# A change to a kernel

A Trainium2 kernel in raw Bass. Each change is traced through the code before it is run; then its result is given, and at the end why.

## The inputs

From the reference program:

~~~python
D_MODEL = 1024
BATCH = 1
SEQ = 1024
DEPTH = 1
N_META = 16
GRID_W = 64
BRANCH_W = D_MODEL // 2
D_MIX = 3 * BRANCH_W
NORM_EPS = 1e-6
NA_HD = 64
NA_HEADS = BRANCH_W // NA_HD
WIN_R = 8
WIN_C = 16
GLA_HEADS = 4
GLA_DV = BRANCH_W // GLA_HEADS
GLA_DK = GLA_DV // 2
GLA_KW = GLA_HEADS * GLA_DK
GLA_LR = 16
GLA_NORMALIZER = 16.0
GLA_CHUNK = 64
GLA_NORM_EPS = 1e-5
RW_N = 64
RW_HEADS = BRANCH_W // RW_N
RW_W_LORA = 64
RW_A_LORA = 64
RW_V_LORA = 32
RW_GN_EPS = 64e-5
CONV_W = 3
NA_COLS = 4 * BRANCH_W
GLA_COLS = 2 * GLA_KW + 2 * BRANCH_W + 2 * GLA_LR
RW_SHIFT_COLS = 3 * BRANCH_W + 2 * RW_W_LORA + 2 * RW_A_LORA
RW_COLS = RW_SHIFT_COLS + BRANCH_W
P_IN = NA_COLS + GLA_COLS + RW_COLS
_first_inputs = first_inputs
_narrow_inputs = first_inputs
DEPTH_2 = 2
N_MIXERS = 2
HEAD_DIM = 64
N_Q_HEADS = D_MODEL // HEAD_DIM
N_KV_HEADS = N_Q_HEADS // 4
GQA_GROUP = N_Q_HEADS // N_KV_HEADS
WINDOW = 128
BLOCK = 128
ROT_DIM = HEAD_DIM // 4
ROPE_THETA = 500000.0
def setup_inputs(seed=0):
    out = dict(first_inputs(seed))
    for name, value in second_inputs(seed + 1).items():
        if name != "x":
            out[name + "_2"] = value
    return out
def setup_inputs(seed=0):
    import zlib
    import numpy as np
    out = dict(_drawn_inputs(seed))
    spreads = {}
    factors = {'attn_sink_2': 64.0, 'lru_b_rgate_2': 55.421, 'lru_b_igate_2': 33.595}
    for name, (base, spread) in spreads.items():
        noise = np.random.default_rng([zlib.crc32(name.encode()), seed]).standard_normal(out[name].shape)
        drawn = base * np.exp(spread * noise) if base else spread * noise
        out[name] = __import__('jax').numpy.asarray(drawn.astype(out[name].dtype))
    for name, factor in factors.items():
        out[name] = (out[name] * factor).astype(out[name].dtype)
    return out
~~~

## The kernel

This version passes the check below. Parts that the changes do not touch are left out, as marked.

~~~python
from contextlib import ExitStack, contextmanager
import numpy as np
import concourse.bass as bass
from concourse import mybir
F32 = mybir.dt.float32
I32 = mybir.dt.int32
U32 = mybir.dt.uint32
ALU = mybir.AluOpType
ACT = mybir.ActivationFunctionType
AX = mybir.AxisListType
P = 128
D = 1024
# ... lines 13 to 27 left out
HALF = (slice(0, 64), slice(64, 128))
# ... lines 29 to 43 left out
        self.sem, self.n = sem, 0
    def up(self, by=1):
        self.n += by
        return self.sem, by
# ... lines 48 to 65 left out
    def sem(self, name):
        t = Tally(self.ctx.enter_context(self.nc.semaphore(f"{name}_{self.number}")))
        self.tallies.append(t)
        return t
# ... lines 70 to 87 left out
        st = Stage(k, sb, ctx)
# ... lines 89 to 219 left out
def attention_branch(k, c, ps, io, hnT, mix, sb):
    nc = k.nc
    with stage(k, sb) as st:
# ... lines 223 to 261 left out
        V, K, Q, G = range(4)
# ... lines 263 to 417 left out
        def fill_tensor(pe, t, part):
# ... lines 419 to 426 left out
            elif lo < 48:
# ... lines 428 to 491 left out
        def span_scalar(ac, kind, p, j):
# ... lines 493 to 501 left out
            elif kind == K:
# ... lines 503 to 663 left out
def gla_branch(k, c, ps, io, hnT, mix, sb):
    nc = k.nc
    with stage(k, sb) as st:
# ... lines 667 to 670 left out
        gd, up = st.sb("gla_gd", [48, COLS]), st.sb("gla_up", [48, 2 * P])
# ... lines 672 to 1060 left out
        def chain_vector(ve, p):
            ve.wait_ge(*decayed.now())
            for i in range(NC - 1):
                for d, old, new in ((0, 1 + i, 2 + i), (1, NC - i, NC - 1 - i)):
                    if i:
                        ve.wait_ge(chain.sem, 30 * p + 2 * i + d - 1)
                    ve.scalar_tensor_tensor(S[d][:, new, :], S[d][:, old, :], dec[p][d][:, old:old + 1], S[d][:, new, :],
                                            ALU.mult, ALU.add).then_inc(*chain.up())
# ... lines 1069 to 1091 left out
        def vector(ve):
# ... lines 1093 to 1112 left out
            chain_vector(ve, 0)
# ... lines 1114 to 1135 left out
            chain_vector(ve, 1)
# ... lines 1137 to 1149 left out
def rwkv_branch(k, c, ps, io, hnT, mix, sb):
    nc = k.nc
    with stage(k, sb) as st:
        PAIRS, GROUPS, FULL = 4, 5, 4
        wb, ahead = k.first + [st.sb("w_block2", [P, KD, P])], [t.now() for t in k.first_in]
        full = lambda name, n=COLS: st.sb("rw_" + name, [P, n])
        r, v, twd, ad = full("r"), full("v"), full("decay_in"), full("alpha_in")
        KB = [st.sb(f"rw_kb{d}", [P, NC + 1, P]) for d in range(2)]
        SLOTS = NC + 1 + FULL
        ar = st.sb("rw_ar", [P, 2, SLOTS, P])
        AR, ar_eye = ([ar[:, 1 - d, s, :] for d in range(2)] for s in (slice(0, NC + 1), slice(NC + 1, SLOTS)))
        gate, bonus, y = full("gate", SEQ), full("bonus", SEQ), full("y", SEQ)
        LANE, ZEROS = 7680, FULL * CH
        work = [st.sb(f"rw_lane{u}", [P, LANE + ZEROS]) for u in range(2)]
        conv = st.sb("rw_conv_cols", [P, 3, 14])
        wup, aup = st.sb("rw_w_up", [P, BW]), st.sb("rw_a_up", [P, BW])
        w0, a0 = st.sb("rw_w0c", [P, 2, 4]), st.sb("rw_a0c", [P, 2, 4])
        vec = {n: st.sb(f"rw_{n}c", [P, 4]) for n in ("k_k", "k_a", "one_k_a", "r_k", "ln_g", "ln_b")}
        dec = [[st.sb(f"rw_dec{x}{d}", [P, NC + 1]) for d in range(2)] for x in range(2)]
        S, eps = st.sb("rw_state", [P, 2, CH]), st.sb("rw_eps", [P, 1])
        m_sc = [st.sb(f"rw_mask{d}", [P, P]) for d in range(2)]
        m_inv = [st.sb(f"rw_mask_inv{x}", [P, CH]) for x in range(2)]
        eye = st.sb("rw_eye", [P, CH])
        w3 = w_blocks(io["w_in"][0])
        s0 = slice(M0, COLS)
        g, small_in, small_done = st.sem("rw_setup"), st.sem("rw_small_in"), st.sem("rw_small_done")
        w_in = [st.sem(f"rw_w_in{i}") for i in range(3)]
        projected, copied, mixed_in, ranked, lora, tanhed = (st.sem(n) for n in (
            "projected", "raw_copied", "convolved", "low_rank", "lora", "tanhed"))
        padded, summed, excluded, grown, first_grown, ended, alpha_k, alpha_meta = (st.sem(n) for n in (
            "padded", "summed", "excluded", "grown", "first_grown", "ended", "alpha_k", "alpha_meta"))
        squared, totalled, capped, rooted, keyed, scaled_r, built = (st.sem(n) for n in (
            "squared", "totalled", "capped", "rooted", "keyed", "scaled_r", "kb_ar_built"))
        mixed_k, bonus_in, bonused, bonus_out, sig, gated = (st.sem(n) for n in (
            "mixed_k", "bonus_in", "bonus_summed", "bonus_out", "sigmoid", "gated"))
        scored, masked, p0_first, p0_made, inv_masked, eyed = (st.sem(n) for n in (
# ... lines 1186 to 1193 stand in the diff
        qp_made, ds_made, qp_ready, ds_ready = (st.sem(n) for n in ("qp_made", "ds_made", "qp_ready", "ds_ready"))
        stepped, state, y_added = st.sem("stepped"), st.sem("state"), st.sem("y_added")
        n_sum, n_cent, n_sq, n_var, n_root, n_chain, n_done = (st.sem(n) for n in (
            "gn_sum", "gn_centred", "gn_squared", "gn_var", "gn_root", "gn_chain", "gn_done"))
        mix_out = st.sem("mix_out")
        out_in, out_made, out_copied = st.sem("out_in"), st.sem("out_made"), st.sem("out_copied")
        class Lane:
            def __init__(self, G):
                t, n = work[G % 2], 1 if G % GROUPS == 0 else FULL
                self.G, self.n, self.p, self.q = G, n, G // GROUPS, G % GROUPS
                self.first = [0, 0] if self.q == 0 else [1 + FULL * (self.q - 1), 1 + NC - FULL * self.q]
                self.F = FULL * self.p + self.q - 1
                self.bank = ps[3 * (G % 2):3 * (G % 2) + 3]
                self.SC = t[:, 0:4 * n * P].rearrange("p (d h c t) -> p d h c t", d=2, h=2, t=P)
                self.KBT = t[:, 2048:2048 + 4 * n * CH].rearrange("p (h d c t) -> p h d c t", d=2, h=2, t=CH)
                self.VU = t[:, 3072:3072 + 4 * n * CH].rearrange("p (d h c t) -> p d h c t", d=2, h=2, t=CH)
                part = lambda i: t[:, 4096 + 512 * i:4096 + 512 * i + 2 * n * CH]
                tall = lambda i: part(i).rearrange("p (h c t) -> p h c t", h=2, t=CH)
                flat = lambda i: part(i).rearrange("p (d c t) -> p d c t", d=2, t=CH)
                self.M, self.MT = (tall(0), tall(1)), (None, tall(4), tall(5), tall(4), tall(5))
                self.TT, self.AKV, self.aT, self.W = tall(2), tall(3), tall(6), tall(0)
                self.Q, self.P1, self.ds = flat(4), flat(5), flat(3)
                self.part = part
            def tall(self, i):
                return self.bank[i][:, 0:2 * self.n * CH].rearrange("p (h c t) -> p h c t", h=2, t=CH)
            def flat(self, i):
                return self.bank[i][:, 0:2 * self.n * CH].rearrange("p (d c t) -> p d c t", d=2, t=CH)
            def wide(self, i):
                return self.bank[i][:, 0:self.n * P].rearrange("p (c x t) -> p c x t", x=2, t=CH)
            def r_and_kbt(self, rows, d, h, i):
                return beside(self.SC[rows, d, h, i, sr], 2048 + ((2 * h + d) * self.n + i) * CH - (((2 * d + h) * self.n + i) * P + CH))
            def tt_to_mt(self, e):
                return 512 * (0, 2, 3, 2, 3)[e]
            def tt_and_mt(self, rows, e, h, i):
                return beside(self.TT[rows, h, i, :], self.tt_to_mt(e))
            def akv_and_a(self, rows, h, i):
                return beside(self.AKV[rows, h, i, :], 3 * 512)
            def u_and_w(self, rows, d, h):
                return beside(self.VU[rows, d, h], 1024 - 2 * d * self.n * CH, 2)
            def units(self):
                return [(h, i) for i in range(self.n) for h in range(2)]
            def cols(self, d):
                return slice(self.first[d], self.first[d] + self.n)
        K_ = lambda d: HALF[d]
        B_ = lambda d: HALF[1 - d]
# ... lines 1239 to 1303 left out
        def group_gpsimd(gp, G):
            L = Lane(G)
            gp.wait_ge(masked.sem, 4 * G + 4)
            for d in range(2):
                gp.tensor_tensor(L.TT[B_(d)], L.SC[B_(d), d, :, :, sa],
                                 eye[B_(d), :].unsqueeze(1).unsqueeze(1).broadcast_to([CH, 2, L.n, CH]),
# ... lines 1310 to 1391 left out
        def r_tensor(pe, p, j, lo=0, hi=KD):
            if lo == 0:
                if p == 0:
                    pe.wait_ge(copied.sem, 4 + j)
                elif j == 0:
                    pe.wait_ge(qp_ready.sem, 2 * GROUPS * p - 1)
                elif j == 1:
# ... lines 1399 to 1434 left out
        def scores_tensor(pe, G, d):
            L = Lane(G)
            if d == 0:
# ... lines 1438 to 1441 left out
                elif L.q == 1:
# ... lines 1443 to 1452 left out
                                  AR[d][HALF[h], L.first[d] + i, :])
            x.then_inc(*scored.up())
        def powers_tensor(pe, G, second):
            L = Lane(G)
            if second:
                pe.wait_ge(p0_first.sem, G + 1)
            elif L.q >= 2:
                pe.wait_ge(qp_ready.sem, 2 * (G - 1))
            for i in range(L.n):
                for h, d in (((1, 0), (0, 1)) if second else ((0, 0), (1, 1))):
                    x = pe.matmul(L.tall(2)[B_(d), h, i, :], AR[d][HALF[h], L.first[d] + i, sa],
                                  KB[d][HALF[h], L.first[d] + i, slot_b(d)])
            x.then_inc(*(p0_made if second else p0_first).up())
        def a_tensor(pe, G):
            L = Lane(G)
            pe.wait_ge(inv_masked.sem, G + 1)
            for i in range(L.n):
                for d in range(2):
                    x = pe.matmul(L.tall(2)[B_(d), :, i, :], AR[d][:, L.first[d] + i, sa], c["ident"][:, :])
            x.then_inc(*a_turned.up())
        def kb_tensor(pe, G):
            L = Lane(G)
            pe.wait_ge(masked.sem, 4 * G + 4)
            for d in range(2):
                for i in range(L.n):
                    for h in range(2):
                        x = pe.transpose(L.flat(h)[:, d, i, :], KB[d][HALF[h], L.first[d] + i, :], c["ident"][HALF[h], HALF[h]])
            x.then_inc(*kb_turned.up())
        def v_turn_tensor(pe, G):
            L = Lane(G)
            pe.wait_ge(a_copied.sem, G + 1)
            for i in range(L.n):
                for d in range(2):
                    at = CH * (L.first[d] + i)
# ... lines 1487 to 1493 stand in the diff
            return L.M[e % 2][B_(d), h, i, :]
        def power_t(L, e, d, h, i):
            return m0_t(L, d, h, i) if e == 0 else L.MT[e][B_(d), h, i, :]
        def square_wait(pe, G, e):
            if e == 0:
                pe.wait_ge(inv_masked.sem, G + 1)
# ... lines 1500 to 1510 stand in the diff
                pe.wait_ge(akv_copied.sem, G + 1)
            else:
                pe.wait_ge(pair_ready.sem, 6 * G + 2 * (e - 2) + h + 1)
        def square_unit(pe, L, e, h, i, side):
            for d in range(2):
                x = pe.matmul(L.tall(0)[side(d), h, i, :], power_t(L, e, d, h, i), power(L, e, d, h, i))
            return x
        def square_t_unit(pe, L, e, h, i, side):
            for d in range(2):
                x = pe.matmul(L.tall(1)[side(d), h, i, :], power(L, e, d, h, i), power_t(L, e, d, h, i))
            return x
        def pair_unit(pe, L, e, h, i):
            for d in range(2):
                x = pe.matmul(L.wide(1 + h)[B_(d), i], power(L, e, d, h, i), L.tt_and_mt(B_(d), e, h, i))
            return x
        def inverse_unit(pe, L, e, h, i):
            for d in range(2):
                x = pe.matmul(L.tall(2)[B_(d), h, i, :], power(L, e, d, h, i), L.TT[B_(d), h, i, :])
            return x
        def level_zero_tensor(pe, G):
            L = Lane(G)
            square_wait(pe, G, 0)
            for h, i in L.units():
                x = square_unit(pe, L, 0, h, i, B_)
                y = square_t_unit(pe, L, 0, h, i, K_)
            x.then_inc(*m_made.up())
            y.then_inc(*mt_made.up())
        def first_square_tensor(pe, G):
            L = Lane(G)
            square_wait(pe, G, 1)
            for h, i in L.units():
                x = square_unit(pe, L, 1, h, i, B_)
            x.then_inc(*m_made.up())
        def level_tensor(pe, G, e):
            L = Lane(G)
            square_wait(pe, G, e)
            for h in range(2):
                pair_wait(pe, G, e, h)
                for i in range(L.n):
                    x = square_unit(pe, L, e, h, i, K_)
                    y = pair_unit(pe, L, e, h, i)
                if h == 1:
                    x.then_inc(*m_made.up())
# ... lines 1554 to 1562 left out
        def fourth_level_tensor(pe, G):
            L = Lane(G)
            square_wait(pe, G, 4)
            pe.wait_ge(pair_ready.sem, 6 * G + 6)
            for h, i in L.units():
                x = square_unit(pe, L, 4, h, i, K_)
                y = inverse_unit(pe, L, 4, h, i)
            x.then_inc(*m_made.up())
            y.then_inc(*tt_made.up())
# ... lines 1572 to 1578 left out
        def akv_unit(pe, L, h, i):
            for d in range(2):
                x = pe.matmul(L.tall(2)[B_(d), h, i, :], L.SC[K_(d), d, h, i, sa], L.VU[K_(d), d, h, i, :])
# ... lines 1582 to 1601 left out
        def uw_unit(pe, L, h, i):
            for d in range(2):
                x = pe.matmul(L.wide(h)[K_(d), i], L.TT[B_(d), h, i, :], L.akv_and_a(B_(d), h, i))
# ... lines 1605 to 1624 left out
        def qpd_tensor(pe, G):
# ... lines 1626 to 1628 left out
            for i in range(L.n):
                for d, h in ((0, 0), (1, 0), (0, 1), (1, 1)):
                    x = pe.matmul(L.wide(2 * d)[HALF[h], i], L.W[B_(d), h, i, :], L.r_and_kbt(B_(d), d, h, i))
# ... lines 1632 to 1650 left out
        def chain_tensor(pe, G, i):
            L = Lane(G)
            if i == 0:
                pe.wait_ge(qp_ready.sem, 2 * G + 2)
                pe.wait_ge(state.sem, states(G - 1, 3))
                pe.wait_ge(y_added.sem, 4 * L.F + 2)
            else:
                pe.wait_ge(state.sem, states(G, i - 1))
            at = (i, L.n - 1 - i)
            for d in range(2):
                for h in range(2):
                    pe.matmul(s_bank[HALF[h], d, :], L.P1[HALF[h], d, at[d], :], S[HALF[h], d, :])
                    x = pe.matmul(y_bank[HALF[1 - h], d, at[d], :], S[HALF[h], d, :], L.Q[HALF[h], d, at[d], :])
            x.then_inc(*stepped.up())
        def out_tensor(pe, first, last):
            for u in range(first, last):
# ... lines 1667 to 1671 left out
                elif u == 18:
# ... lines 1673 to 1676 left out
        def last_tensor(pe):
            G = GROUPS * PAIRS - 1
            level_tensor(pe, G, 3)
            chain_tensor(pe, G - 1, 0)
            out_tensor(pe, 0, 1)
            chain_tensor(pe, G - 1, 1)
            fourth_level_tensor(pe, G)
            chain_tensor(pe, G - 1, 2)
            out_tensor(pe, 1, 2)
            chain_tensor(pe, G - 1, 3)
# ... lines 1687 to 1693 left out
            for i in range(4):
                chain_tensor(pe, G, i)
# ... lines 1696 to 1702 left out
        def between_tensor(pe, p):
            G, old, new = GROUPS * p - 1, p > 0, p < PAIRS
            if old:
# ... lines 1706 to 1708 left out
                chain_tensor(pe, G - 1, 0)
                if new:
                    lora_tensor(pe, p, range(6, 12))
                chain_tensor(pe, G - 1, 1)
                fourth_level_tensor(pe, G)
                chain_tensor(pe, G - 1, 2)
            if new:
                k_tensor(pe, p, 0)
            if old:
                chain_tensor(pe, G - 1, 3)
# ... lines 1719 to 1727 left out
            elif new:
                lora_tensor(pe, p, range(12))
            for i in range(4):
# ... lines 1731 to 1733 left out
                if old:
                    chain_tensor(pe, G, i)
# ... lines 1736 to 1749 left out
        def tensor(pe):
            for i in range(2):
                block_tensor(pe, i, ps[3 * i:3 * i + 3], enumerate(SPANS))
            for p in range(PAIRS):
                between_tensor(pe, p)
                G = GROUPS * p
                scores_tensor(pe, G, 0)
                powers_tensor(pe, G, False)
                gate_tensor(pe, p, 6, 7)
                scores_tensor(pe, G, 1)
                powers_tensor(pe, G, True)
                gate_tensor(pe, p, 7, 8)
                a_tensor(pe, G)
                kb_tensor(pe, G)
                gate_tensor(pe, p, 8, 10)
                v_turn_tensor(pe, G)
                gate_tensor(pe, p, 10, 11)
                for q in range(GROUPS):
                    G = GROUPS * p + q
                    level_zero_tensor(pe, G)
                    if q:
                        last_level_and_akv_tensor(pe, G)
                        first_level_and_uw_tensor(pe, G)
                    else:
                        gate_tensor(pe, p, 11, 12)
                        akv_tensor(pe, G)
                        gate_tensor(pe, p, 12, 13)
                        first_level_tensor(pe, G)
                        gate_tensor(pe, p, 13, 15)
                    level_tensor(pe, G, 2)
                    if q:
                        qpd_tensor(pe, G - 1)
                    else:
                        gate_tensor(pe, p, 15, 16)
                    if q == GROUPS - 1:
                        break
                    level_tensor(pe, G, 3)
                    scores_tensor(pe, G + 1, 0)
# ... lines 1788 to 1805 stand in the diff
                ac.wait_ge(projected.sem, first + j + 1)
                ac.activation(raw[:, 1 + col:1 + col + n], bank[j][:, 0:n], ACT.Copy).then_inc(*counted.up())
        def lora_scalar(ac, p):
            bank, (sig0, _, sig1, _) = Lane(GROUPS * p).bank, temps(p)[0]
            for i in range(12):
                which, j, d = i // 6, i % 6 // 2, i % 2
                col, n = SPANS[j]
                ac.wait_ge(ranked.sem, 12 * p + i + 1)
                bias = (w0, a0)[which][:, d, p:p + 1]
                if which == 0:
                    ac.activation((sig0, sig1)[d][:, col:col + n], bank[i % 3][:, 0:n], ACT.Sigmoid, bias=bias).then_inc(*lora.up())
                elif j == 0:
                    ac.activation(KB[d][:, 0, slot_b(d)][:, M0:], bank[i % 3][:, 0:META], ACT.Sigmoid,
                                  bias=bias).then_inc(*alpha_meta.up())
                    ac.activation(KB[d][:, 1:1 + (n - META) // CH, slot_b(d)], by_chunk(bank[i % 3][:, META:n]), ACT.Sigmoid,
                                  bias=bias).then_inc(*lora.up())
                else:
                    ac.activation(KB[d][:, col // CH:(col + n) // CH, slot_b(d)], by_chunk(bank[i % 3][:, 0:n]), ACT.Sigmoid,
                                  bias=bias).then_inc(*lora.up())
        def grow_scalar(ac, p, d):
            excl, csum = temps(p)[0][2 * d:2 * d + 2]
            ac.wait_ge(summed.sem, 3 * p + 1 + 2 * d)
            ac.activation(KB[d][:, :, slot_k(d)], by_chunk(csum), ACT.Exp, scale=DECAY).then_inc(*grown.up())
            ends, out = by_chunk(csum), dec[p % 2][d]
            if d == 0:
                ac.activation(out[:, :], ends[:, :, CH - 1], ACT.Exp, scale=-DECAY).then_inc(*ended.up())
            else:
                ac.activation(out[:, 0:1], ends[:, 0:1, CH - 1], ACT.Exp, scale=-DECAY).then_inc(*ended.up())
                ac.activation(out[:, 1:], ends[:, 1:, 0], ACT.Exp, scale=-DECAY).then_inc(*ended.up())
        def alpha_scalar(ac, p, d):
            excl, col = temps(p)[0][2 * d], slice(p, p + 1)
            ac.wait_ge(excluded.sem, 2 * p + d + 1)
            ac.activation(AR[d][:, :, sa], by_chunk(excl), ACT.Exp, scale=-DECAY).then_inc(*first_grown.up())
            ac.wait_ge(first_grown.sem, 2 * p + d + 1)
            ac.wait_ge(lora.sem, 12 * p + 12)
            ac.wait_ge(alpha_meta.sem, 2 * p + 2)
            ac.activation(by_chunk(excl), KB[d][:, :, slot_b(d)], ACT.Identity, bias=vec["one_k_a"][:, col],
                          scale=vec["k_a"][:, col]).then_inc(*alpha_k.up())
        def m_scalar(ac, G, e):
            L = Lane(G)
            ac.wait_ge(m_made.sem, 5 * G + e)
# ... lines 1847 to 1858 stand in the diff
            ac.activation(L.aT, L.tall(2), ACT.Copy).then_inc(*a_copied.up())
            ac.wait_ge(kb_turned.sem, G + 1)
            for h in range(2):
                ac.activation(L.KBT[:, h], L.flat(h), ACT.Copy).then_inc(*kb_copied.up())
            ac.wait_ge(v_turned.sem, G + 1)
            for d in range(2):
                ac.activation(L.VU[K_(d), d], L.tall(2)[K_(d)], ACT.Copy).then_inc(*v_copied.up())
        def akv_scalar(ac, G):
            L = Lane(G)
            ac.wait_ge(akv_made.sem, G + 1)
            if G >= 2:
                ac.wait_ge(state.sem, states(G - 2, 3))
            ac.activation(L.AKV, L.tall(2), ACT.Copy).then_inc(*akv_copied.up())
        def uw_scalar(ac, G):
            L = Lane(G)
            for d, h in ((0, 0), (1, 0), (0, 1)):
                ac.wait_ge(uw_made.sem, 2 * G + 1 + h)
                ac.activation(L.u_and_w(B_(d), d, h), L.wide(h)[K_(d)], ACT.Copy).then_inc(*uw_copied.up())
        def norm_root_scalar(ac, p):
            for i in range(2):
                t = norm_tmp(p, i)
                ac.wait_ge(n_var.sem, 2 * p + i + 1)
                ac.activation(t, ps[6 + i][:, :], ACT.Ln, bias=eps[:, 0:1], scale=1.0 / CH).then_inc(*n_root.up())
                ac.wait_ge(*n_root.now())
                ac.activation(t, t, ACT.Exp, scale=-0.5).then_inc(*n_root.up())
        def out_scalar(ac, q):
            ac.wait_ge(out_made.sem, q + 1)
            ac.activation(out_kept(q), ps[q % 3][:, :], ACT.Copy).then_inc(*out_copied.up())
        def between_scalar(ac, p):
            G, old, new = GROUPS * p - 1, p > 0, p < PAIRS
            if new:
                _, raw_z, raw_x, (kx, kk, nrm), _ = temps(p)
                zb, xb = Lane(GROUPS * p).bank, Lane(GROUPS * p + 1).bank
            if old:
# ... lines 1893 to 1965 left out
                    if q == GROUPS - 1:
                        break
                    m_scalar(ac, G, 4)
                    m_scalar(ac, G, 5)
                    front_scalar(ac, G + 1)
            between_scalar(ac, PAIRS)
            out_scalar(ac, 2)
            out_scalar(ac, 3)
        def convolve(ve, out, blk, raw, copies):
            tap = lambda i: conv[:, i, blk:blk + 1]
            ve.wait_ge(copied.sem, copies)
            ve.tensor_scalar(out[:, s0], raw[:, 1 + M0:1 + COLS], tap(1), None, ALU.mult).then_inc(*mixed_in.up())
            ve.wait_ge(*mixed_in.now())
            ve.scalar_tensor_tensor(out[:, s0], raw[:, M0:COLS], tap(0), out[:, s0], ALU.mult, ALU.add).then_inc(*mixed_in.up())
            ve.wait_ge(*mixed_in.now())
            ve.scalar_tensor_tensor(out[:, s0], raw[:, 2 + M0:2 + COLS], tap(2), out[:, s0], ALU.mult,
                                    ALU.add).then_inc(*mixed_in.up())
        def sums_vector(ve, p, d):
            sig_, csum = temps(p)[0][2 * d:2 * d + 2]
            ve.wait_ge(lora.sem, 12 * p + 5 + d)
            ve.wait_ge(padded.sem, 8 * p + 4)
            for ins in chunk_sums(ve, csum, sig_, keep, d):
                ins.then_inc(*summed.up())
        def masks_vector(ve, G, d):
            L = Lane(G)
            mask = m_sc[1 if d and L.q else 0]
            ve.wait_ge(scored.sem, 2 * G + d + 1)
            for h in range(2):
                ve.tensor_tensor(L.SC[:, d, h], L.bank[h][:, 0:L.n * P].rearrange("p (c t) -> p c t", t=P),
                                 mask[:, :].unsqueeze(1).broadcast_to([P, L.n, P]), ALU.mult).then_inc(*masked.up())
        def powers_vector(ve, G):
            L = Lane(G)
            ve.wait_ge(p0_made.sem, G + 1)
            ve.tensor_tensor(L.part(0).rearrange("p (u t) -> p u t", t=CH),
# ... lines 2000 to 2019 stand in the diff
            ve.tensor_tensor(L.part(2), L.bank[2][:, 0:2 * L.n * CH], L.part(2), ALU.add).then_inc(*tt_added.up())
        def uw_vector(ve, G):
            L = Lane(G)
            ve.wait_ge(uw_made.sem, 2 * G + 2)
            ve.tensor_copy(L.u_and_w(B_(1), 1, 1), L.wide(1)[K_(1)]).then_inc(*uw_second.up())
        def qpd_vector(ve, G):
            L = Lane(G)
            ve.wait_ge(qp_made.sem, G + 1)
            for d in range(2):
                ve.tensor_tensor(beside(L.Q[:, d], 512, 2), L.wide(2 * d),
                                 beside(AR[d][:, L.cols(d), sr], (NC + 1 - L.first[d]) * P, 2),
                                 ALU.add).then_inc(*qp_ready.up())
            ve.wait_ge(ds_made.sem, G + 1)
            ve.wait_ge(ended.sem, 3 * (L.p + 1))
            for d in range(2):
                ve.tensor_tensor(L.ds[:, d], L.flat(1)[:, d],
                                 dec[L.p % 2][d][:, L.cols(d)].unsqueeze(2).broadcast_to([P, L.n, CH]),
                                 ALU.mult).then_inc(*ds_ready.up())
            if L.q:
                y_vector(ve, G, False)
        def chain_vector(ve, G, i):
            L = Lane(G)
            if L.q == 0:
                ve.wait_ge(ds_ready.sem, 2 * G + 2)
                ve.tensor_copy(S[:, :, :], L.ds[:, :, 0, :]).then_inc(*state.up())
                return
            at = (i, L.n - 1 - i)
            ve.wait_ge(stepped.sem, FULL * L.F + i + 1)
            ve.wait_ge(ds_ready.sem, 2 * G + 2)
            for d in range(2):
                ve.scalar_tensor_tensor(S[:, d, :], s_bank[:, d, :],
                                        dec[L.p % 2][d][:, L.first[d] + at[d]:L.first[d] + at[d] + 1], L.ds[:, d, at[d], :],
                                        ALU.mult, ALU.add).then_inc(*state.up())
        def y_vector(ve, G, chained):
# ... lines 2054 to 2064 left out
                    ve.tensor_copy(part, bank).then_inc(*y_added.up())
                    continue
                ve.wait_ge(y_added.sem, y_added.n - d)
                if chained:
                    ve.tensor_tensor(part[HALF[0]], bank[HALF[1]], part[HALF[0]], ALU.add)
                    ve.tensor_tensor(part[HALF[1]], bank[HALF[0]], part[HALF[1]], ALU.add).then_inc(*y_added.up())
                else:
                    ve.tensor_tensor(part, bank, part, ALU.add).then_inc(*y_added.up())
        def growth_vector(ve, p, d):
            ve.wait_ge(grown.sem, 4 * p + (1 + d))
            ve.wait_ge(alpha_k.sem, 2 * p + d + 1)
            ve.tensor_tensor(KB[d][:, :, slot_b(d)], KB[d][:, :, slot_b(d)], KB[d][:, :, slot_k(d)],
                             ALU.mult).then_inc(*keyed.up())
        def key_vector(ve, p, d):
            excl, kx = temps(p)[0][2 * d], temps(p)[3][0]
            ve.wait_ge(alpha_k.sem, 2 * p + d + 1)
            ve.wait_ge(mixed_in.sem, 6 + 9 * p + 3)
            ve.wait_ge(padded.sem, 8 * p + 8)
            ve.tensor_tensor(excl, kx, excl, ALU.mult).then_inc(*mixed_k.up())
        def norm_vector(ve, p):
            col = lambda n: vec[n][:, p:p + 1]
            for i in range(2):
                s, tmp = slice(512 * i, 512 * i + 512), norm_tmp(p, i)
                ve.wait_ge(n_root.sem, 4 * p + 2 * i + 2)
                ve.scalar_tensor_tensor(y[:, s], y[:, s], col("ln_g"), tmp, ALU.mult, ALU.mult).then_inc(*n_chain.up())
                ve.wait_ge(*n_chain.now())
                ve.scalar_tensor_tensor(y[:, s], y[:, s], col("ln_b"), bonus[:, s], ALU.add, ALU.add).then_inc(*n_chain.up())
                ve.wait_ge(*n_chain.now())
                ve.tensor_tensor(y[:, s], y[:, s], gate[:, s], ALU.mult).then_inc(*n_done.up())
        def between_vector(ve, p):
            G, old, new = GROUPS * p - 1, p > 0, p < PAIRS
            if new:
                (excl0, _, excl1, _), raw_z, raw_x, (kx, kk, nrm), tmp = temps(p)
            if old:
# ... lines 2099 to 2105 stand in the diff
                    sums_vector(ve, p, 0)
                chain_vector(ve, G - 1, 3)
                y_vector(ve, G - 1, True)
                tt_vector(ve, G, 5)
                if new:
                    sums_vector(ve, p, 1)
                uw_vector(ve, G)
            elif new:
                ve.wait_ge(padded.sem, 8)
            if old:
                qpd_vector(ve, G)
            if new:
                convolve(ve, kx, p + 4, raw_z, copies_done(p, 0))
                if not old:
                    for d in range(2):
                        sums_vector(ve, p, d)
            for i in range(4):
                if old:
                    chain_vector(ve, G, i)
                if new:
                    (growth_vector if i < 2 else key_vector)(ve, p, i % 2)
            if old:
                y_vector(ve, G, True)
            if new:
                for d, excl in enumerate((excl0, excl1)):
                    ve.wait_ge(mixed_k.sem, 2 * p + d + 1)
                    ve.wait_ge(keyed.sem, 3 * p + d + 1)
                    ve.tensor_tensor(KB[d][:, :, slot_k(d)], KB[d][:, :, slot_k(d)], by_chunk(excl),
                                     ALU.mult).then_inc(*built.up())
                for j, (col, n) in enumerate(SPANS):
                    ve.wait_ge(totalled.sem, 3 * p + j + 1)
                    ve.tensor_scalar(nrm[:, col:col + n], Lane(GROUPS * p + 1).bank[j][:, 0:n], 1e-24, None,
                                     ALU.max).then_inc(*capped.up())
            if old:
# ... lines 2140 to 2161 left out
                ve.wait_ge(*mixed_in.now())
                ve.scalar_tensor_tensor(tmp, tmp, vec["r_k"][:, p:p + 1], r[:, X0:], ALU.mult, ALU.mult).then_inc(*bonus_in.up())
            if new:
                convolve(ve, v, p + 8, raw_z, copies_done(p, 2))
            elif old:
                norm_vector(ve, p - 1)
        def bonus_vector(ve, p):
            ve.wait_ge(*mixed_in.now())
            if p:
                ve.wait_ge(n_done.sem, 2 * p)
            for i in range(2):
                s = slice(512 * i, 512 * i + 512)
                ve.wait_ge(bonused.sem, 2 * p + i + 1)
                ve.tensor_tensor(bonus[:, s], ps[6 + i][:, :], v[:, X0 + 512 * i:X0 + 512 * i + 512], ALU.mult).then_inc(*bonus_out.up())
        def gate_vector(ve, p, i):
            s = slice(512 * i, 512 * i + 512)
            ve.wait_ge(sig.sem, 2 * p + i + 1)
            ve.tensor_tensor(gate[:, s], Lane(GROUPS * p + 1).bank[i][:, :], gate[:, s], ALU.mult).then_inc(*gated.up())
        def vector(ve):
            ve.wait_ge(small_in.sem, 16 * 10)
            ve.tensor_scalar(vec["one_k_a"][:, :], vec["k_a"][:, :], -1.0, 1.0, ALU.mult, ALU.add).then_inc(*small_done.up())
            ve.tensor_scalar(vec["r_k"][:, :], vec["r_k"][:, :], 0.5, None, ALU.mult).then_inc(*small_done.up())
            ve.wait_ge(small_done.sem, 2)
            convolve(ve, twd, 12, temps(0)[1], 3)
            convolve(ve, ad, 13, temps(0)[2], 6)
            ve.wait_ge(g.sem, g.n)
            for p in range(PAIRS):
                between_vector(ve, p)
                G = GROUPS * p
                masks_vector(ve, G, 0)
                masks_vector(ve, G, 1)
                powers_vector(ve, G)
                if p:
                    norm_vector(ve, p - 1)
# ... lines 2196 to 2202 stand in the diff
                    if q:
                        uw_vector(ve, G - 1)
                    else:
                        gate_vector(ve, p, 0)
                    pair_vector(ve, G, 2)
                    if q:
                        qpd_vector(ve, G - 1)
                    if q == 0:
                        gate_vector(ve, p, 1)
                    if q == 1:
                        chain_vector(ve, G - 1, 0)
                    if q == GROUPS - 1:
                        break
                    pair_vector(ve, G, 3)
# ... lines 2217 to 2230 stand in the diff
        setup_gpsimd(nc.gpsimd)
        gpsimd(nc.gpsimd)
        sync(nc.sync)
        tensor(nc.tensor)
        scalar(nc.scalar)
        vector(nc.vector)
def load_out_project(sp, src, blocks, w, wt, xt, src_in, w_in, taken, beside=lambda t: None):
    wv = w.rearrange("(b p) n -> p b n", p=P)
    def rows(t):
        sp.dma_start(xt[t % 4][:, :, :],
                     src[0:blocks, :, t * P:(t + 1) * P].rearrange("b p t -> p b t")).then_inc(*src_in[t % 4].up(16))
        beside(t)
    rows(0)
    for b in range(0, blocks, 2):
        sp.dma_start(wt[:, b:b + 2, :], wv[:, b:b + 2, :]).then_inc(*w_in[b // 2].up(16))
    for t in range(1, 4):
        rows(t)
    for t in range(4, NT):
        sp.wait_ge(taken.sem, 2 * (t - 3))
        rows(t)
def out_products(pe, ps, blocks, wt, xt, src_in, w_in, used, taken):
    for t in range(NT):
        u = t % 4
        pe.wait_ge(src_in[u].sem, 16 * (t // 4 + 1))
        if t >= 4:
            pe.wait_ge(taken.sem, 2 * (t - 3))
        for b in range(blocks):
            if t == 0 and b % 2 == 0:
                pe.wait_ge(w_in[b // 2].sem, 16)
            for h in range(2):
                m = pe.matmul(ps[2 * u + h][:, :], xt[u][:, b, :], wt[:, b, 512 * h:512 * h + 512], start=b == 0,
                              stop=b == blocks - 1)
        m.then_inc(*used.up())
def block_one_out(k, ps, io, mix, X, sb):
# ... lines 2265 to 2506 left out
def transpose_x(nc, c, ps, X, xT, st, x_in=None):
# ... lines 2508 to 2536 left out
def windowed_attention(k, c, ps, io, X, mix, sb):
    nc = k.nc
    with stage(k, sb) as st:
# ... lines 2540 to 2667 left out
        def turn_tensor(pe, s):
# ... lines 2669 to 2673 left out
            elif s >= 2:
                pe.wait_ge(sined.sem, s - 1)
            pe.matmul(turn_bank(s)[:, :], rot[:, :], raw[:, side(s)]).then_inc(*turned.up())
        def block_product(pe, p, name, weights, x):
# ... lines 2678 to 2680 left out
            elif p + back >= 0:
# ... lines 2682 to 2781 left out
        def join(ve, out, a, b, op=ALU.add):
            ve.tensor_tensor(out, a, b, op).then_inc(*joined.up())
        def join_raw(ve, s, a, b, op=ALU.add):
# ... lines 2785 to 3582 left out
def moe(k, c, ps, io, layer, X, rows, out, sb):
    nc = k.nc
    with stage(k, sb) as st:
# ... lines 3586 to 3737 left out
        def tensor(pe):
            pe.matmul(ps[7][:, 0:P], c["ones"][:, :], c["before"][:, :]).then_inc(*placed.up())
            for k in range(NT + 2):
# ... lines 3741 to 3764 left out
                if k >= 2:
# ... lines 3766 to 3769 left out
                    elif k >= 4:
# ... lines 3771 to 4075 left out
            ve.tensor_reduce(aff[:, 0, NE:], c["after"][:, :], AX.X, ALU.add).then_inc(*numbered.up())
# ... lines 4077 to 4445 left out
~~~

## The check

Each version is built for the chip and then run in the instruction-level simulator with its race detector on. The run must end, and the outputs must be finite and agree with the reference within bounds. A version can fail by a data race, a semaphore race, a deadlock, NaN or inf, wrong values, a read of memory that it has not written, or a refusal by the build. The simulator fills memory that was never written with NaN and refuses most reads of bytes that still belong to an earlier tile. The race detector takes semaphore waits and drains, with what follows from them, as order. Queue order serves between TensorE's matmuls and transposes, except in the row-tile case below; on another engine it does not order a compute instruction's write after an earlier compute instruction's read, whatever the distance. It also counts as data races, when nothing orders them, two engines on one PSUM bank and 32-partition quadrant, reads included; two matmuls from different row tiles of one tiling mode into one bank and quadrant; and two Pool instructions in which different Q7 cores both read or both write the same 16 partitions, the cores being counted from each operand's start partition. A wait on an engine's compute instruction covers its earlier compute instructions. Most reads of SBUF or PSUM bytes last written under another tensor's name are refused, padding included.

## Change 1, to the kernel above

~~~diff
--- before.py
+++ after.py
@@ -1186,8 +1186,8 @@
             "scored", "masked", "inv_first", "inv_made", "inv_masked", "eyed"))
         a_turned, a_copied, kb_turned, kb_copied, v_turned, v_copied = (st.sem(n) for n in (
             "a_turned", "a_copied", "kb_turned", "kb_copied", "v_turned", "v_copied"))
-        m_made, m_copied, m5_second, mt_made, mt_copied, mt_second = (st.sem(n) for n in (
-            "m_made", "m_copied", "m5_second", "mt_made", "mt_copied", "mt_second"))
+        m_made, m_copied, mt_made, mt_copied = (st.sem(n) for n in (
+            "m_made", "m_copied", "mt_made", "mt_copied"))
         pair_made, pair_ready, tt_made, tt_added = (st.sem(n) for n in ("pair_made", "pair_ready", "tt_made", "tt_added"))
         akv_made, akv_copied, uw_made, uw_copied, uw_second = (st.sem(n) for n in (
             "akv_made", "akv_copied", "uw_made", "uw_copied", "uw_second"))
@@ -1487,7 +1487,7 @@
                     x = pe.matmul(L.tall(2)[K_(d), :, i, :], v[:, at:at + CH], c["ident"][:, :])
             x.then_inc(*v_turned.up())
         def m_copies(G, e):
-            return 7 * G + (0, 1, 2, 4, 6, 7)[e]
+            return 8 * G + (0, 1, 2, 4, 6, 8)[e]
         def m0_t(L, d, h, i):
             return L.SC[B_(d), d, h, i, sa]
         def power(L, e, d, h, i):
@@ -1500,11 +1500,8 @@
                 pe.wait_ge(kb_copied.sem, 2 * G + 2)
                 return
             pe.wait_ge(m_copied.sem, m_copies(G, e))
-            if e == 5:
-                pe.wait_ge(m5_second.sem, G + 1)
-            elif e == 1:
-                pe.wait_ge(mt_copied.sem, G + 1)
-                pe.wait_ge(mt_second.sem, G + 1)
+            if e == 1:
+                pe.wait_ge(mt_copied.sem, 2 * G + 2)
         def pair_wait(pe, G, e, h):
             if e == 1:
                 pe.wait_ge(eyed.sem, 2 * G + 2)
@@ -1788,18 +1785,18 @@
                     powers_tensor(pe, G + 1, False)
                     if q >= 2:
                         chain_tensor(pe, G - 1, 0)
+                    powers_tensor(pe, G + 1, True)
+                    fourth_level_tensor(pe, G)
                     scores_tensor(pe, G + 1, 1)
-                    powers_tensor(pe, G + 1, True)
                     if q >= 2:
                         chain_tensor(pe, G - 1, 1)
-                    fourth_level_tensor(pe, G)
-                    if q >= 2:
-                        chain_tensor(pe, G - 1, 2)
                     a_tensor(pe, G + 1)
                     kb_tensor(pe, G + 1)
                     if q >= 2:
+                        chain_tensor(pe, G - 1, 2)
+                    v_turn_tensor(pe, G + 1)
+                    if q >= 2:
                         chain_tensor(pe, G - 1, 3)
-                    v_turn_tensor(pe, G + 1)
             last_tensor(pe)
         def copy_raw(ac, raw, bank, first, counted):
             for j, (col, n) in enumerate(SPANS):
@@ -1847,12 +1844,13 @@
             if e <= 2:
                 ac.activation(L.M[e % 2], L.tall(0), ACT.Copy).then_inc(*m_copied.up())
                 return
-            for d in range(2 if e < 5 else 1):
+            for d in range(2):
                 ac.activation(L.M[e % 2][B_(d)], L.tall(0)[K_(d)], ACT.Copy).then_inc(*m_copied.up())
         def mt_scalar(ac, G):
             L = Lane(G)
             ac.wait_ge(mt_made.sem, G + 1)
-            ac.activation(L.MT[1][B_(0)], L.tall(1)[K_(0)], ACT.Copy).then_inc(*mt_copied.up())
+            for d in range(2):
+                ac.activation(L.MT[1][B_(d)], L.tall(1)[K_(d)], ACT.Copy).then_inc(*mt_copied.up())
         def front_scalar(ac, G):
             L = Lane(G)
             ac.wait_ge(a_turned.sem, G + 1)
@@ -2000,20 +1998,12 @@
                              L.bank[2][:, 0:2 * L.n * CH].rearrange("p (u t) -> p u t", t=CH),
                              m_inv[1 if L.q else 0][:, :].unsqueeze(1).broadcast_to([P, 2 * L.n, CH]),
                              ALU.mult).then_inc(*inv_masked.up())
-        def mt_vector(ve, G):
-            L = Lane(G)
-            ve.wait_ge(mt_made.sem, G + 1)
-            ve.tensor_copy(L.MT[1][B_(1)], L.tall(1)[K_(1)]).then_inc(*mt_second.up())
         def pair_vector(ve, G, e):
             L = Lane(G)
             for h in range(2):
                 ve.wait_ge(pair_made.sem, 6 * G + 2 * (e - 1) + h + 1)
                 ve.tensor_tensor(beside(L.TT[:, h], L.tt_to_mt(e + 1), 2), L.wide(1 + h),
                                  beside(L.TT[:, h], LANE - (4096 + 512 * 2 + h * L.n * CH), 2), ALU.add).then_inc(*pair_ready.up())
-        def m5_vector(ve, G):
-            L = Lane(G)
-            ve.wait_ge(m_made.sem, 5 * G + 5)
-            ve.tensor_copy(L.M[1][B_(1)], L.tall(0)[K_(1)]).then_inc(*m5_second.up())
         def tt_vector(ve, G, e):
             L = Lane(G)
             ve.wait_ge(tt_made.sem, 2 * G + e - 3)
@@ -2099,7 +2089,6 @@
                 pair_vector(ve, G, 3)
                 chain_vector(ve, G - 1, 0)
                 chain_vector(ve, G - 1, 1)
-                m5_vector(ve, G)
                 tt_vector(ve, G, 4)
                 chain_vector(ve, G - 1, 2)
                 if new:
@@ -2196,7 +2185,6 @@
                 bonus_vector(ve, p)
                 for q in range(GROUPS):
                     G = GROUPS * p + q
-                    mt_vector(ve, G)
                     if q:
                         tt_vector(ve, G - 1, 5)
                     pair_vector(ve, G, 1)
@@ -2217,14 +2205,13 @@
                     masks_vector(ve, G + 1, 0)
                     if q >= 2:
                         chain_vector(ve, G - 1, 0)
+                    powers_vector(ve, G + 1)
                     masks_vector(ve, G + 1, 1)
-                    powers_vector(ve, G + 1)
                     if q >= 2:
                         chain_vector(ve, G - 1, 1)
-                    m5_vector(ve, G)
+                        chain_vector(ve, G - 1, 2)
                     tt_vector(ve, G, 4)
                     if q >= 2:
-                        chain_vector(ve, G - 1, 2)
                         chain_vector(ve, G - 1, 3)
                         y_vector(ve, G - 1, True)
             between_vector(ve, PAIRS)
~~~

### Trace

1. Hunks in order.
 - Semaphores: `m5_second` and `mt_second` go; the tuple has four names for four strings.
 - `m_copies`: 7 per group becomes 8, and the last entry 7 becomes 8.
 - `square_wait`: level 5 waits on `m_copied` only; level 1 waits on `mt_copied` at 2G+2.
 - Tensor queue: `powers_tensor(G+1, True)` and `fourth_level_tensor(G)` move ahead of `scores_tensor(G+1, 1)`; chain steps 1 to 3 move among `a`, `kb` and `v_turn`.
 - `m_scalar` at e=5 copies both halves; `mt_scalar` copies both halves into `MT[1]` (part 4).
 - `mt_vector` and `m5_vector` are deleted, with their calls in `between_vector` and the loop.
 - Vector queue: `powers_vector(G+1)` precedes `masks_vector(G+1, 1)`; chain 2 precedes `tt_vector(G, 4)`.

2. Counts. `m_scalar` gives 1 increment at e=1, 1 at e=2, then 2 each at e=3, 4, 5, which is 8 per group. The table (0,1,2,4,6,8) matches. At G=0, level 4 waits 6 and level 5 waits 8; at G=1, level 1 waits 9; at G=19, level 5 waits 160, the total for 20 groups. `mt_copied` gets 2 per group, so 2G+2 is exact. Both semaphores are incremented by ScalarE alone in the printed lines, so no different set of increments can meet the wait. Some tensor lines (1554-1562, 1572-1578, 1582-1601) are left out and could use either count; only the changed lines show a use that needed altering.

3. New ScalarE operands. `ac.activation(L.MT[1][B_(d)], L.tall(1)[K_(d)], ACT.Copy)` for d=1 reads PSUM partitions 64-127 and writes SBUF 0-63. At d=0 it reads 0-63 and writes 64-127. The Trainium skill's PSUM page allows ScalarE to read PSUM, and both are fp32 with partitions on dim 0. The e=5 copy has the form already used for both halves at e=3 and e=4. Legal.

4. Is part 4 free when ScalarE writes its second half? Part 4 was `L.Q` of group G-2, read by `chain_tensor(G-2, 0..3)`. In the inner loop those chain steps still stand before `level_zero_tensor(G)`: chain 3 of G-1 now follows `v_turn_tensor(G+1)`, and the next trip begins with `level_zero_tensor(G+1)`. `ac.wait_ge(mt_made.sem, G + 1)` therefore covers the earlier TensorE reads. The earlier vector write of Q was waited on through `qp_ready` by those chains. At a pair boundary, `between_tensor` runs the old chains before the new group 0. The later vector write into part 4 by `pair_vector(G, 2)` follows `pair_made`, whose matmuls come after the `mt_copied` wait. It closes.

5. The second half of `M[1]` at e=5. Its old content is e=3, read at level 3. `ac.wait_ge(m_made.sem, 5 * G + e)` at 5G+5 is met by `fourth_level_tensor`, later in the TensorE queue. Readers at level 5 that go through `square_wait` wait 8G+8. Bank 0 of lane G is read only by ScalarE now, and that same wait covers it before level 5 and later users of the bank. ScalarE and VectorE no longer share this read.

6. `powers_tensor(G+1, True)` close behind the first half. The first half uses rows 0-63 into output 64-127 for d=0; the second uses rows 64-127 into the same bank 2 and quadrants. These are different row tiles, so queue order is not enough. `pe.wait_ge(p0_first.sem, G + 1)` remains inside the function, and the producer precedes it. Removing the scores from between them loses no ordering.

7. Could `fourth_level_tensor(G)` collide where it now stands? It writes lane G banks 0 and 2, while scores, powers, a and kb write lane G+1's banks. Bank 0 is guarded by 8G+6, which means the e=4 copies are complete. Bank 2 is guarded by `pair_ready` 6G+6, the last pair read. The row tiles match level 3: squares go from B_ rows to K_, and `inverse_unit` goes from B_ rows to B_ in bank 2 as `pair_unit` did. Safe.

8. Does `inv_masked` now promise too little, since `powers_vector` precedes the second masks? `a_tensor` needs only bank 2 released, and `powers_vector` is bank 2's reader. `kb_tensor` overwrites banks 0 and 1, which the masks read, and has its own `pe.wait_ge(masked.sem, 4 * G + 4)`. `level_zero_tensor` reads `SC` through `m0_t`; it waits `kb_copied` 2G+2, which follows `kb_turned`, which follows `masked` 4G+4. The GpSimd group also waits 4G+4. So every printed reader of `SC` for d=1 is ordered.

9. Does `powers_vector` write part 0 too early? That is W of G-1, read by `qpd_tensor(G-1)`, which comes earlier in TensorE's queue than the powers. `p0_made` covers it. For `uw_vector`'s write the Trainium skill's Vector page warns that the DRAIN after every DVE op is not a visibility fence, so queue order is not used: the qpd reads must follow the `uw` copies (their wait lines, 1626-1628, are left out and unaltered), and p0 follows them.

10. Deadlock walk, q=2, G=2.
 - VectorE does `pair_vector(2,3)` and `masks(3,0)`, then chain 0, which waits for TensorE chain 0, issued after the first powers.
 - `powers_vector(3)` waits for `p0_made`; TensorE issues that next, needing only `p0_first`.
 - `masks(3,1)` waits for `scores(3,1)`, behind `fourth_level(2)`. That needs ScalarE's `m_scalar(2,4)` (from level 3) and `pair_ready` 18, already produced.
 - Vector chain 1 needs TensorE chain 1 right after those scores; its `state` comes from vector chain 0.
 - Vector chain 2 needs TensorE chain 2 behind `a` and `kb`. These wait on `inv_masked` and `masked` 16, both earlier in VectorE's queue.
 - TensorE chain 3 is behind `v_turn(3)`, which waits for `a_copied`. ScalarE reaches it after `m_scalar(2,5)`, whose `m_made` 15 came from `fourth_level(2)`.
 - `tt_vector(2,4)` needs the same finished level; vector chain 3 follows.
 No cycle. For q=0 and q=1 the chain lines are skipped on both queues. At q=4 both queues break before this block, and the between functions keep their order with the deleted calls gone.

11. Could `tt_vector(G,4)` arriving after chain 2 starve TensorE? Between `fourth_level(G)` and chain 3, TensorE waits on nothing from `tt_added` in the printed lines. Its natural consumer, level 5, stands in the next trip. `scores_tensor(G+1,1)` has partly omitted waits (1443-1452); any bank release it needs comes from `masks(G+1,0)`, earlier on VectorE.

12. Values. The same copies are made by another engine, fp32 to fp32; no sum changes its order.

13. Weighing. No printed line leaves an access unordered or a cycle. The riskiest new access is ScalarE's second-half write of `MT[1]` over Q of G-2, closed by `ac.wait_ge(mt_made.sem, G + 1)` behind the chains in TensorE's queue. The residue is an unseen use of the altered counts. The forecast is a pass.

Verdict before the run: it passes the check (chance of passing: 87 in 100).

### Result

The version passed the check. It also gave the right result on a Trainium2 chip.

## Why change 1 passed

A near version deadlocked:

~~~text
DeadlockException: Deadlock detected!
simulate(): machine quiescent with 31 timeline(s) still parked — deadlock:
  core 0 I-13335: parked on SemWait { wait: SyncWait { sync_type: semaphore, id: 248, ant_name: Some("akv_made_5"), wait_mode: sem_ge_imm, wait_value: Some(2), wait_reg: None }, receive_overhead_ns: 8 }
  core 0 I-14377: parked on SemWait { wait: SyncWait { sync_type: semaphore, id: 246, ant_name: Some("tt_made_5"), wait_mode: sem_ge_imm, wait_value: Some(2), wait_reg: None }, receive_overhead_ns: 7 }
[cut]
~~~

From that version to this one:

~~~diff
--- before.py
+++ after.py
@@ -2211,5 +2211,5 @@
                         chain_vector(ve, G - 1, 1)
                         chain_vector(ve, G - 1, 2)
-                        tt_vector(ve, G, 4)
+                    tt_vector(ve, G, 4)
                     if q >= 2:
                         chain_vector(ve, G - 1, 3)
~~~

The place most likely to break is the vector queue where `chain_vector(ve, G - 1, 2)` moved up to the earlier `if q >= 2:`, directly before `tt_vector(ve, G, 4)`. In the passing version `tt_vector(ve, G, 4)` stands at loop level, so it runs for q = 0 to 3 of each pair; the last group gets it in `between_vector`.

In the near version it sat inside the `if`, so groups 0 and 1 of each pair skipped it. At q=1, `tt_vector(ve, G - 1, 5)` for G=1 waits `tt_made` at 2·0+5−3 = 2, which is the parked wait. `fourth_level_tensor` for group 0 gives the first `tt_made`; the second must come from that group's last level, in `last_level_and_akv_tensor`. That function likely waits for the missing `tt_added`; its body is left out and the message is cut. The other parked wait, `akv_made` at 2, is `akv_scalar` for G=1 (G+1 = 2), fed by the same TensorE function, so both waits point to it.

The deciding rule comes from the code: work that every group's later level consumes must run for every q. The unconditional call keeps it. The rest holds by recount: `m_copied` gives 1+1+2+2+2 = 8 per group, and `mt_copied` gives 2.

The trace in hindsight. The forecast was right. Step 10 came nearest, but traced only `tt_vector(2,4)` at q=2 and never noted that the call must run at q=0 and q=1.

Step 5 is false: "Bank 0 of lane G is read only by ScalarE now"; `masks_vector` reads `L.bank[h]` with h=0 and `qpd_vector` reads `L.wide(2 * d)` with d=0.

Step 4 is false for q=2: "waited on through `qp_ready` by those chains"; there G-2 is a q=0 group with no chain steps, and `powers_tensor` for G supplies the wait with `2 * (G - 1)`.

Step 1 is inexact: "chain steps 1 to 3 move among `a`, `kb` and `v_turn`" holds for steps 2 and 3 only; step 1 now stands after `scores_tensor(pe, G + 1, 1)` and still before `a_tensor`.

Steps 2, 9 and 11 rested partly on left-out lines; the pass settles, for the simulator, that no unseen use of the altered counts breaks.

To carry over. When calls are moved into or beside a conditional in an unrolled queue, check for the skipped trips too that each call whose result a later level consumes still runs, and count the waits it feeds.
